# A change to a kernel

A Trainium2 kernel in raw Bass. Each change is traced through the code before it is run; then its result is given, and at the end why.

## The inputs

From the reference program:

~~~python
D_MODEL = 1024
BATCH = 1
SEQ = 256
DEPTH = 2
DEC_BATCH = 8
DEC_SEQ = 16
PAST_LEN = 512
CHUNK = 64
Q_BLOCK = 128
HEAD_DIM = 64
H_SB = 6
H_FOX = 6
H_DSA = 6
MIX_W = 6 * 64
IDX_HEADS = 4
IDX_DIM = 64
TOPK_MAX = 256
N_BRANCH = 3
D_FF = 2816
ROPE_THETA = 10000.0
EPS = 1e-6
FFN_RES = 0.5
N_MOD = 9
N_NORM = 6
SPLIT_SIZES = (3 * MIX_W, 3 * MIX_W, H_FOX, 3 * MIX_W, IDX_HEADS * IDX_DIM, IDX_DIM, IDX_HEADS, N_BRANCH * D_MODEL)
N_IN = 9 * MIX_W + H_FOX + IDX_HEADS * IDX_DIM + IDX_DIM + IDX_HEADS + N_BRANCH * D_MODEL
kernel_name = 'hybrid_streaming_sb_fox_dsa_step'
_drawn_inputs = setup_inputs
def setup_inputs(seed: int = 0) -> dict:
    key = jax.random.key(seed)
    ks = jax.random.split(key, 21)
    def nrm(k, shape):
        return jax.random.normal(k, shape, dtype=jnp.float32)
    kv_sb = (DEPTH, DEC_BATCH, PAST_LEN, H_SB, HEAD_DIM)
    kv_fox = (DEPTH, DEC_BATCH, PAST_LEN, H_FOX, HEAD_DIM)
    kv_dsa = (DEPTH, DEC_BATCH, PAST_LEN, H_DSA, HEAD_DIM)
    return {
        'x_prompt': nrm(ks[0], (BATCH, SEQ, D_MODEL)),
        'x_sample': nrm(ks[1], (DEC_BATCH, DEC_SEQ, D_MODEL)),
        'cache_sb_k': nrm(ks[2], kv_sb),
        'cache_sb_v': nrm(ks[3], kv_sb),
        'cache_fox_k': nrm(ks[4], kv_fox),
        'cache_fox_v': nrm(ks[5], kv_fox),
        'cache_fox_logf': jax.nn.log_sigmoid(1.0 + 0.5 * nrm(ks[6], (DEPTH, DEC_BATCH, PAST_LEN, H_FOX))),
        'cache_dsa_k': nrm(ks[7], kv_dsa),
        'cache_dsa_v': nrm(ks[8], kv_dsa),
        'cache_dsa_kidx': nrm(ks[9], (DEPTH, DEC_BATCH, PAST_LEN, IDX_DIM)),
        'c_prompt': nrm(ks[10], (BATCH, D_MODEL)),
        'c_sample': nrm(ks[11], (DEC_BATCH, D_MODEL)),
        'norm_g': 1.0 + 0.05 * nrm(ks[12], (DEPTH, N_NORM, D_MODEL)),
        'w_ada': nrm(ks[13], (DEPTH, D_MODEL, N_MOD * D_MODEL)) * (0.5 * D_MODEL ** -0.5),
        'b_ada': 0.02 * nrm(ks[14], (DEPTH, N_MOD * D_MODEL)),
        'ffn_w_in': nrm(ks[15], (DEPTH, 2, D_MODEL, 2 * D_FF)) * D_MODEL ** -0.5,
        'ffn_w_out': nrm(ks[16], (DEPTH, 2, D_FF, D_MODEL)) * D_FF ** -0.5,
        'w_in': nrm(ks[17], (DEPTH, D_MODEL, N_IN)) * D_MODEL ** -0.5,
        'b_forget': 1.0 + 0.1 * nrm(ks[18], (DEPTH, H_FOX)),
        'w_branch': nrm(ks[19], (DEPTH, N_BRANCH, MIX_W, D_MODEL)) * MIX_W ** -0.5,
        'w_out': nrm(ks[20], (DEPTH, D_MODEL, D_MODEL)) * D_MODEL ** -0.5,
    }
def setup_inputs(seed=0):
    import zlib
    import numpy as np
    out = dict(_drawn_inputs(seed))
    spreads = {}
    factors = {}
    for name, (base, spread) in spreads.items():
        noise = np.random.default_rng([zlib.crc32(name.encode()), seed]).standard_normal(out[name].shape)
        drawn = base * np.exp(spread * noise) if base else spread * noise
        out[name] = __import__('jax').numpy.asarray(drawn.astype(out[name].dtype))
    for name, factor in factors.items():
        out[name] = (out[name] * factor).astype(out[name].dtype)
    return out
~~~

## The kernel

This version passes the check below. Parts that the changes do not touch are left out, as marked.

~~~python
import concourse.bass as bass
from concourse import mybir
from contextlib import ExitStack, contextmanager
ALU = mybir.AluOpType
ACT = mybir.ActivationFunctionType
AXX = mybir.AxisListType.X
F32 = mybir.dt.float32
P = 128
D = 1024
KD = D // P
NPROMPT = 256
NB = 8
NT = 16
NSAMPLE = NB * NT
T = NPROMPT + NSAMPLE
TT = T // P
DEPTH = 2
PAST = 512
KEYS = PAST + NT
PC = PAST // P
NH = 6
HD = 64
NPAIR = NH // 2
MIX = NH * HD
NBR = 3
SB, FOX, DSA = range(NBR)
# ... lines 27 to 33 left out
TOPK_P = NPROMPT // 4
TOPK_S = KEYS // 4
NEG = -1e30
TAKEN = -3e38
COL_QKV = [0, 3 * MIX, 6 * MIX + NH]
COL_F = 6 * MIX
# ... lines 40 to 47 stand in the diff
U_IN = [N_ADA0, 0]
# ... lines 49 to 55 left out
UNITS = U_OUT[1] + N_OUT
# ... lines 57 to 62 stand in the diff
            return ctx.enter_context(nc.sbuf_tensor(name, [P, width], F32))
        def sem(name):
            return ctx.enter_context(nc.semaphore(name))
        X = sb("X", KD * T)[:, :].rearrange("p (k t) -> p k t", k=KD)
# ... lines 67 to 69 left out
        RING = sb("RING", 2 * 4096)
        QKT = sb("QKT", NBR * 2 * NPAIR * NPROMPT)[:, :].rearrange(
            "p (r i a t) -> p r i a t", r=NBR, i=2, a=NPAIR)
        QBLK = sb("QBLK", NBR * NPAIR * NB * 32)[:, :].rearrange(
            "p (r a b c) -> p r a b c", r=NBR, a=NPAIR, b=NB)
        OTR = sb("OT", NBR * NPAIR * T)
        OT = OTR[:, :].rearrange("p (g t) -> p g t", t=T)
# ... lines 77 to 79 left out
        MASKS = sb("MASKS", 3 * 2 * NPROMPT)[:, :].rearrange("p (r q k) -> p r q k", r=3, q=2)
        IDENT = sb("IDENT", P)
# ... lines 82 to 86 left out
        BSB = sb("BSB", KEYS)
# ... lines 88 to 92 left out
        DMB = sb("DMB", 2 * NPROMPT)[:, :].rearrange("p (q k) -> p q k", q=2)
        QC = sb("QC", 2 * 96)[:, :].rearrange("p (s c) -> p s c", s=2)
        OU = sb("OU", P)
        ST = sb("ST", 64)
# ... lines 97 to 101 left out
        def qr(off, n):
            return QR[:, off:off + n]
# ... lines 104 to 112 left out
        QK = qr(0, NBR * TT * 2 * MIX).rearrange("p (r t c) -> p r t c", r=NBR, t=TT)
        VT = qr(6912, NBR * TT * MIX).rearrange("p (r t c) -> p r t c", r=NBR, t=TT)
        QX = 10368
# ... lines 116 to 121 stand in the diff
        KI2 = OTR[:, o:o + TT * P].rearrange("p (t c) -> p t c", t=TT); o += TT * P
        KIC = OTR[:, o:o + PC * NB * HD].rearrange("p (c w) -> p c w", c=PC); o += PC * NB * HD
# ... lines 124 to 129 left out
        KITP = qr(o, NPROMPT); o += NPROMPT
        assert o <= 6912
# ... lines 132 to 143 stand in the diff
        def by_parity(ap, h, heads, width):
# ... lines 145 to 148 left out
        PS = ctx.enter_context(nc.psum_tensor("PS", [P, 8, 512], F32))
        g_s = nc.dram_tensor("scr_g_sample", (NB * NH, KEYS), F32, kind="Internal").ap()
        g_p = nc.dram_tensor("scr_g_prompt", (NH, NPROMPT), F32, kind="Internal").ap()
        m_s = nc.dram_tensor("scr_mask_sample", (NSAMPLE, KEYS), F32, kind="Internal").ap()
# ... lines 153 to 170 left out
        qk_ready, qk_free = sem("qk_ready"), sem("qk_free")
# ... lines 172 to 176 left out
        msk_ready, msk_stored = sem("msk_ready"), sem("msk_stored")
        s_ready, z_ready, e_ready = sem("ps_ready"), sem("pz_ready"), sem("pe_ready")
        p_done, pt_ready, pt_copied = sem("p_probs_ready"), sem("ppt_ready"), sem("ppt_copied")
        po_ready, po_copied = sem("ppo_ready"), sem("ppo_copied")
        k_full = [sem("k_full0"), sem("k_full1")]
        v_full = [sem("v_full0"), sem("v_full1")]
        k_used, o_ready, o_free = sem("k_used"), sem("o_ready"), sem("o_free")
        pv_ready, ou_ready = sem("pv_ready"), sem("ou_ready")
        kt_ready, kt_free = sem("kt_ready"), sem("kt_free")
# ... lines 186 to 192 stand in the diff
        block = ctx.enter_context(nc.Block())
        def settle(eng):
            eng.sem_inc(settled, 1)
        @contextmanager
        def loop(eng, start, end):
            settle(eng)
            with eng.Fori(start, end) as i:
                yield i
        def chained(eng, chain):
            n = [0]
            def begin():
                settle(eng)
                eng.sem_clear(chain)
                n[0] = 0
            def link(ins):
                n[0] += 1
                ins.then_inc(chain, 1)
                eng.wait_ge(chain, n[0])
            return begin, link
        def sample_cols(ap):
            return ap[:, :, NPROMPT:T].rearrange("p k (b t) -> p k b t", b=NB)
        @contextmanager
# ... lines 215 to 230 stand in the diff
                         t["x_prompt"].rearrange("o (t p) d -> p (o t) d", p=P)).then_inc(in_x, 16)
            sp.dma_start(qr(2048, 1024), t["x_sample"].rearrange("b t d -> (b t) d")).then_inc(in_x, 16)
# ... lines 233 to 235 left out
            sp.dma_start(IDENT[:, :], t["k_ident"]).then_inc(in_k, 16)
            sp.dma_start(ROPE, t["k_rope"]).then_inc(in_k, 16)
            sp.dma_start(BSB[0:96, :], t["k_bsb"]).then_inc(in_k, 16)
# ... lines 239 to 257 left out
            def swiglu_weights(l, f, before, beside=None):
# ... lines 259 to 283 left out
                with loop(sp, 1, 4) as mp:
                    sp.wait_ge(half_used, l * 8 + mp + 4 * f)
                    load(u, ffn_out(l, f, u, mp, 0))
                    sp.wait_ge(y_ready, l * 24 + mp * 2 + Y_BASE[f])
                    load(u + 1, ffn_out(l, f, u + 1, mp, 1))
            with sp.Fori(0, DEPTH) as l:
                sp.wait_ge(bg_free, l + 1)
                sp.dma_start(BGR[0:72, :], t["b_ada"][l].rearrange("(m p) -> m p", p=P)).then_inc(bg_full, 16)
                sp.dma_start(BGR[72:120, :], t["norm_g"][l].rearrange("n (k p) -> (n k) p", p=P)).then_inc(bg_full, 16)
                sp.dma_start(BF[:, :], t["b_forget"][bass.ds(l, 1), :].to_broadcast([P, NH])).then_inc(bf_full, 16)
# ... lines 294 to 337 left out
                sp.dma_start(g_s, GX[0:48, :]).then_inc(g_stored, 16)
                sp.wait_ge(g_ready, l * 2 + 2)
                sp.dma_start(g_p, RSTD[0:NH, 0:NPROMPT]).then_inc(g_stored, 16)
                def gates(g):
# ... lines 342 to 398 stand in the diff
                w = t["w_out"][l].rearrange("(k p) n -> p k n", p=P)
# ... lines 400 to 406 left out
        def _(pe):
# ... lines 408 to 411 left out
            for g in range(6):
                pe.wait_ge(xt_free, g + 1)
                for j in range(4):
                    k, tt = 4 * (g % 2) + j, g // 2
# ... lines 416 to 484 left out
            def swiglu_out(l, f):
                u = U_OUT[f]
                pe.wait_ge(gu_free, l * 44 + (22 * f + 24))
                with loop(pe, 0, 4) as mp:
                    for half in range(2):
                        full(l, u + half, mp)
                        w = ring((u + half) % 2, NFF // 2, 256)
                        for m in range(2):
                            if half == 0:
                                pe.wait_ge(y_free, l * 24 + mp * 2 + (Y_BASE[f] + m + 1))
                            for k in range(NFF // 2):
                                mm = pe.matmul(PS[:, m, 0:T], w[:, k, m * P:(m + 1) * P],
                                               HID[:, half * (NFF // 2) + k, :],
                                               start=(half == 0 and k == 0), stop=(half == 1 and k == NFF // 2 - 1))
                            if half == 1:
                                mm.then_inc(y_ready, 1)
                        if half == 0:
                            mm.then_inc(half_used, 1)
            with pe.Fori(0, DEPTH) as l:
                mean_square(l, 0)
                pe.wait_ge(bg_full, l * 32 + 32)
                pe.transpose(PS[:, 7, 0:120], BGR[0:120, :], IDENT[0:120, 0:120]).then_inc(bg_ready, 1)
                for a in range(N_ADA0):
# ... lines 508 to 538 left out
                def gate_tile(n, bank):
                    u = U_GATE + n // 3
                    if n % 3 == 0:
                        full(l, u)
                    if n >= 2 and bank < 4:
                        pe.wait_ge(gate_taken, l * 24 + n - 1)
                    w = ring(u % 2, KD, MIX)
                    for k in range(KD):
                        mm = pe.matmul(PS[:, bank, 0:T], w[:, k, (n % 3) * P:(n % 3 + 1) * P], H[:, k, :],
                                       start=(k == 0), stop=(k == KD - 1))
                    mm.then_inc(gate_ready, 1)
                for n in range(GATES[0]):
                    gate_tile(n, n % 2)
                pe.wait_ge(rope_done, l + 1)
# ... lines 553 to 560 stand in the diff
                            mm.then_inc(qk_ready, 1)
# ... lines 562 to 564 left out
                for tt in range(2):
                    pe.wait_ge(it_free, l * 8 + (tt + 1))
                    for a in range(2):
                        pe.transpose(PS[:, 5 + tt, a * P:(a + 1) * P], IDX[:, tt, a * P:(a + 1) * P], IDENT[:, :])
                    pe.transpose(PS[:, 5 + tt, 2 * P:3 * P], KI2[:, tt, :], IDENT[:, :]).then_inc(it_ready, 1)
# ... lines 570 to 574 left out
                pe.transpose(PS[:, 6, 0:P], KI2[:, 2, :], IDENT[:, :]).then_inc(it_ready, 1)
                pe.wait_ge(ki_full, l * 64 + 64)
                for bp in range(4):
                    pe.wait_ge(it_free, l * 8 + (5 + bp))
# ... lines 579 to 585 stand in the diff
# ... lines 586 to 591 left out
                for h in range(IH):
# ... lines 593 to 599 left out
                    if h in (1, 2):
                        pe.wait_ge(relu_ready, l * 6 + 1)
# ... lines 602 to 610 stand in the diff
# ... lines 611 to 618 left out
                for it in range(6):
# ... lines 620 to 637 left out
                    for h in range(NH):
                        for kt in range(2):
                            mm = pe.matmul(PS[64 * (h % 2):64 * (h % 2) + 64, 7, (h // 2) * P:(h // 2 + 1) * P],
                                           VT[:, r, kt, h * HD:(h + 1) * HD],
                                           PTP[:, (h % 2) * NPAIR + h // 2, kt, :],
# ... lines 643 to 699 stand in the diff
# ... lines 700 to 730 left out
        def _(act):
# ... lines 732 to 767 left out
            def take_y(l, i, base):
                for m in range(KD):
                    act.wait_ge(y_ready, l * 24 + (base + m + 1))
                    A(SQ[:, m, :], PS[:, m % 2, 0:T], ACT.Square).then_inc(sq_ready, 1)
                    A(Y[:, m, 0:NPROMPT], PS[:, m % 2, 0:NPROMPT], ACT.Identity, scale=MOD[:, (3 * i + 2) * KD + m, 0:1])
                    A(Y[:, m, NPROMPT:T], PS[:, m % 2, NPROMPT:T], ACT.Copy).then_inc(y_free, 1)
            with act.Fori(0, DEPTH) as l:
                squares_of_x(l, 0)
                rstd(l, 0)
                act.wait_ge(coef_ready, l * 2 + 1)
# ... lines 778 to 808 left out
                def take_gate(n, bank):
                    act.wait_ge(gate_ready, l * 24 + (n + 1))
                    A(G[:, n, :], PS[:, bank, 0:T], ACT.Sigmoid).then_inc(gate_taken, 1)
                act.wait_ge(p_free, l * 30 + 33)
                for name, r, src in (("sb_k", SB, QK), ("sb_v", SB, VT), ("fox_k", FOX, QK), ("fox_v", FOX, VT),
# ... lines 814 to 819 left out
                    act.dma_start(t[f"o_{name}_p"][l].rearrange("o (t p) h d -> p (o t) (h d)", p=P),
                                  src[:, r, 0:2, cols]).then_inc(stored, 16)
                    act.dma_start(t[f"o_{name}_s"][l].rearrange("b t h d -> (b t) (h d)"), src[:, r, 2, cols]).then_inc(stored, 16)
                act.dma_start(t["o_dsa_kidx_p"][l].rearrange("o (t p) d -> p (o t) d", p=P), IDX[:, 0:2, IH * HD:IH * HD + HD]).then_inc(kidx_stored, 16)
                act.dma_start(t["o_dsa_kidx_s"][l].rearrange("b t d -> (b t) d"), IDX[:, 2, IH * HD:IH * HD + HD]).then_inc(kidx_stored, 16)
# ... lines 825 to 835 stand in the diff
                                link(A(QBLK[0:64, r, :, :, 0:NT], src[0:64], ACT.Copy))
                                A(QBLK[64:128, r, :, :, NT:2 * NT], src[64:128], ACT.Copy).then_inc(qk_free, 1)
                            n += 1
                act.wait_ge(qip_zero, l + 1)
                for tt in range(2):
                    act.wait_ge(it_ready, l * 8 + (tt + 1))
                    begin()
                    link(A(QIT[:, :, tt * P:(tt + 1) * P], PS[:, 5 + tt, 0:2 * P].rearrange("p (a t) -> p a t", a=2), ACT.Copy))
                    A(KITP[:, tt * P:(tt + 1) * P], PS[:, 5 + tt, 2 * P:3 * P], ACT.Copy).then_inc(it_free, 1)
                act.wait_ge(it_ready, l * 8 + 3)
                begin()
                for par in range(2):
                    s = slice(64 * par, 64 * par + 64)
                    for h in range(IH):
                        dst = QIP[s, h, :].rearrange("p (i c) -> p i c", c=160)[:, :, NT * par:NT * par + NT]
                        src = PS[s, 5, h * P:(h + 1) * P].rearrange("p (i z t) -> p i z t", z=2, t=NT)[:, :, par, :]
# ... lines 852 to 857 left out
                src = PS[:, 6, 0:P].rearrange("p (i z t) -> p i z t", z=2, t=NT)
# ... lines 859 to 863 left out
                for n in range(6):
# ... lines 865 to 869 left out
                    else:
                        A(RL[:, 0:KEYS].rearrange("p (s k) -> p s k", s=2), PS[:, 4 + 2 * (n % 2):6 + 2 * (n % 2), 0:264],
                          ACT.Relu, scale=1 / 16).then_inc(relu_ready, 1)
# ... lines 873 to 880 stand in the diff
                    act.wait_ge(z_ready, l * 6 + (it + 1))
                    if r == SB:
# ... lines 883 to 892 left out
                    for g in range(3):
                        act.wait_ge(pt_ready, l * 18 + (3 * it + g + 1))
                        A(PTP[:, 2 * g:2 * g + 2, :, :], PS[:, 5 + (3 * it + g) % 2, :].rearrange("p (h k q) -> p h k q", h=2, k=2),
                          ACT.Copy).then_inc(pt_copied, 1)
# ... lines 897 to 922 stand in the diff
# ... lines 923 to 927 left out
            for g in range(6):
                act.wait_ge(xt_ready, 6 + g + 1)
                k0, tt = 4 * (g % 2), g // 2
# ... lines 931 to 936 left out
        def _(dve):
            begin, link = chained(dve, vch)
# ... lines 939 to 1038 left out
            def reverse_product(out, factors, zero):
# ... lines 1040 to 1055 stand in the diff
                begin()
                dve.wait_ge(bg_ready, l + 1)
                V.tensor_copy(BG[:, :], PS[:, 7, 0:120]).then_inc(bg_free, 1)
# ... lines 1059 to 1085 left out
                reverse_scan(GX[0:48, 0:KEYS - 1], GS[0:48, 1:KEYS], ZERO[0:48, 1:KEYS], 0).then_inc(g_ready, 1)
                link(V.memset(RSTD[0:NH, NPROMPT - 1:NPROMPT], 0.0))
                reverse_scan(RSTD[0:NH, 0:NPROMPT - 1], VAR[0:NH, 1:NPROMPT], ZERO[0:NH, 1:NPROMPT], 0).then_inc(g_ready, 1)
                dve.wait_ge(g_stored, l * 32 + 32)
                for tt in range(TT):
# ... lines 1091 to 1097 stand in the diff
                    link(V.tensor_copy(QI2[:, :, z * HD:(z + 1) * HD], IDX[:, 2, 0:IH * HD].rearrange("p (h d) -> p h d", h=IH)))
                dve.sem_inc(dup_ready, 1)
                V.memset(QIP, 0.0).then_inc(qip_zero, 1)
                for qt in range(2):
# ... lines 1102 to 1106 left out
                    for h in range(1, IH):
                        ins = V.scalar_tensor_tensor(out=ISC[:, 0:256], in0=by_parity(RL, h, IH, 256), scalar=w[:, h:h + 1],
                                                     in1=ISC[:, 0:256], op0=ALU.mult, op1=ALU.add)
# ... lines 1110 to 1116 stand in the diff
                begin()
# ... lines 1118 to 1131 stand in the diff
                    r, qt = it // 2, it % 2
                    begin()
# ... lines 1134 to 1136 left out
                    for z in range(2):
                        S = PS[:, 2 * z:2 * z + 2, :].rearrange("p b (h k) -> p (b h) k", h=2)[:, 0:NPAIR, :]
                        bias = (MASKS[:, 0, qt, :], None, DMB[:, qt, :])[r]
                        bias = GB[:, z::2, :] if r == FOX else bias[:, None, :].to_broadcast([P, NPAIR, NPROMPT])
# ... lines 1141 to 1144 left out
                    if r == SB:
# ... lines 1146 to 1149 left out
                        V.tensor_tensor(EP[:, :, 0:NPROMPT - 1], EP[:, :, 0:NPROMPT - 1], ZP[:, :, 0:NPROMPT - 1],
                                        ALU.mult).then_inc(p_done, 1)
                        dve.wait_ge(p_done, l * 6 + (it + 1))
                    else:
# ... lines 1154 to 1156 left out
                        link(V.reciprocal(ST[:, 16:16 + NH], ST[:, 8:8 + NH]))
                        V.tensor_tensor(EP, EP, ST[:, 16:16 + NH][..., None].to_broadcast([P, NH, NPROMPT]), ALU.mult).then_inc(p_done, 1)
# ... lines 1159 to 1222 stand in the diff
                    for n in range(NBR):
                        dve.wait_ge(br_ready, l * 24 + m * 3 + (n + 1))
                        g = G[:, m + n * KD, :]
                        dst = MG[:, m, :] if n == 0 else MGT
                        V.tensor_tensor(dst, PS[:, n, 0:T], g, ALU.mult).then_inc(br_free, 1)
# ... lines 1228 to 1278 left out
~~~

## The check

Each version is built for the chip and then run in the instruction-level simulator with its race detector on. The run must end, and the outputs must be finite and agree with the reference within bounds. A version can fail by a data race, a semaphore race, a deadlock, NaN or inf, wrong values, a read of memory that it has not written, or a refusal by the build. The simulator fills memory that was never written with NaN and refuses most reads of bytes that still belong to an earlier tile. The race detector takes semaphore waits and drains, with what follows from them, as order. Queue order serves between TensorE's matmuls and transposes, except in the row-tile case below; on another engine it does not order a compute instruction's write after an earlier compute instruction's read, whatever the distance. It also counts as data races, when nothing orders them, two engines on one PSUM bank and 32-partition quadrant, reads included; two matmuls from different row tiles of one tiling mode into one bank and quadrant; and two Pool instructions in which different Q7 cores both read or both write the same 16 partitions, the cores being counted from each operand's start partition. A wait on an engine's compute instruction covers its earlier compute instructions. Most reads of SBUF or PSUM bytes last written under another tensor's name are refused, padding included.

## Change 1, to the kernel above

~~~diff
--- before.py
+++ after.py
@@ -40,8 +40,10 @@
 COL_IDX = 9 * MIX + NH
 NIDX = IH * HD + HD + IH
 COL_GATE = COL_IDX + NIDX
-GATES = [6, 8, 9, 16]
-GATE_AT = [16, 18, 20, 21, 22, 23, 24]
+GATES = [6, 8, 9]
+GATE_AT = [9, 10, 11, 12, 13, 14, 15]
+GATE_STEP = {s: GATE_AT[6] + s for s in range(9)}
+ROUND_STEP = {s: 2 for s in range(8)}
 N_IN, N_OUT, N_PROJ, N_GATE, N_BRANCH, N_WOUT = 11, 8, 10, 8, 4, 2
 N_ADA = 18
 N_ADA0 = 6
@@ -57,6 +59,7 @@
 assert UNITS % 2 == 0
 Y_BASE = [0, 2 * KD, KD]
 NSTEP = NB * NBR
+assert TOPK_P % 8 == 0 and TOPK_S // 8 == 2 * NB
 def program(nc, t):
     with ExitStack() as ctx:
         def sb(name, width):
@@ -116,6 +119,9 @@
         GS, GX, LFC = qr(QX, KEYS), qr(QX + KEYS, KEYS), qr(QX + 2 * KEYS, PC * 48)
         RT = qr(QX, 2304)
         RL, ISC, WK = qr(QX, 1024), qr(QX + 1024, KEYS), qr(QX + 1024 + KEYS, KEYS)
+        KNT = [RING[:, 3072:4096], RING[:, 7168:8192]]
+        KNT = [KNT[r // 2][:, (r % 2) * MIX:(r % 2 + 1) * MIX].rearrange("p (a t) -> p a t", a=NPAIR) for r in range(NBR)]
+        WKS = RING[:, 7168 + MIX:7168 + MIX + KEYS]
         M8 = ST[:, 56:64]
         IDX = OTR[:, 0:TT * NIDX].rearrange("p (t c) -> p t c", t=TT)
         o = TT * NIDX
@@ -132,12 +138,13 @@
         ZP, EP, LP = (qr(i * 1536, 1536).rearrange("p (h k) -> p h k", h=NH) for i in range(3))
         PTP = qr(3 * 1536, 1536).rearrange("p (h k q) -> p h k q", h=NH, k=2)
         GB = qr(QX, 1536).rearrange("p (h k) -> p h k", h=NH)
-        KC = qr(0, 3840).rearrange("p (s c w) -> p s c w", s=2, c=PC + 1)
-        VC = qr(3840, 3840).rearrange("p (s c w) -> p s c w", s=2, c=PC + 1)
-        KT = qr(7680, NPAIR * KEYS).rearrange("p (a k) -> p a k", a=NPAIR)
-        o = 7680 + NPAIR * KEYS
-        ZS, ES0, ES1, LS, BFX, BDX = (qr(o + i * KEYS, KEYS) for i in range(6))
+        KC = qr(0, 3072).rearrange("p (s c w) -> p s c w", s=2, c=PC)
+        VC = qr(3072, 3840).rearrange("p (s c w) -> p s c w", s=2, c=PC + 1)
+        KT = qr(6912, NPAIR * KEYS).rearrange("p (a k) -> p a k", a=NPAIR)
+        o = 6912 + NPAIR * KEYS
+        ZS, ES0, ES1, LS, BX0, BX1 = (qr(o + i * KEYS, KEYS) for i in range(6))
         ES = (ES0, ES1)
+        BX = (BX0, BX1)
         PTS = qr(o + 6 * KEYS, 480).rearrange("p (c q) -> p c q", q=96)
         o += 6 * KEYS + 480
         assert o <= 12960
@@ -186,7 +193,7 @@
         qc_ready, ss_ready, zs_ready, es_ready = sem("qc_ready"), sem("ss_ready"), sem("zs_ready"), sem("es_ready")
         ps_ready = sem("sprobs_ready")
         st_ready, st_copied = sem("st_ready"), sem("st_copied")
-        bfx_full, bdx_full = sem("bfx_full"), sem("bdx_full")
+        bx_full = [sem("bx_full0"), sem("bx_full1")]
         gate_ready, gate_taken = sem("gate_ready"), sem("gate_taken")
         br_ready, br_free, mg_ready = sem("br_ready"), sem("br_free"), sem("mg_ready")
         out_ready, out_stored = sem("out_ready"), sem("out_stored")
@@ -215,16 +222,6 @@
         def by_two(eng, start, end):
             with loop(eng, start // 2, end // 2) as half:
                 yield half * 2
-        def sweep(eng, step):
-            step(0, 0)
-            step(0, 1)
-            with by_two(eng, 0, NB - 2) as b0:
-                for j in range(2, 8):
-                    step(b0, j)
-            for j in range(2, 6):
-                step(NB - 2, j)
-        def has(b0, j):
-            return not isinstance(b0, int) or 0 <= b0 * NBR + j < NSTEP
         @block.sync
         def _(sp):
             sp.dma_start(qr(0, 2048).rearrange("p (t d) -> p t d", t=2),
@@ -342,57 +339,61 @@
                     u = U_GATE + g
                     sp.wait_ge(gate_ready, l * 24 + 3 * (g - 1))
                     load(u, by_k(u, w, COL_GATE + g * MIX, MIX))
-                for g in range(2, 7):
+                for g in range(2, 4):
                     gates(g)
                 sp.wait_ge(g_stored, l * 32 + 32)
                 sp.wait_ge(is_done, l + 1)
                 sp.dma_start(GB, g_p.rearrange("(o h) k -> o h k", o=1).to_broadcast([P, NH, NPROMPT])).then_inc(gb_full, 16)
-                sp.wait_ge(msk_ready, l * 3 + 3)
-                sp.dma_start(m_s, WK).then_inc(msk_stored, 16)
-                gates(7)
+                gates(4)
                 sp.wait_ge(stored, l * 208 + 208)
                 settle(sp)
                 sp.wait_ge(po_copied, l * 6 + 6)
-                sp.wait_ge(msk_stored, l * 16 + 16)
                 settle(sp)
-                def load_keys(b0, j):
-                    b, r = b0 + j // 3, j % 3
-                    st = l * NSTEP + b0 * 3 + j
+                def load_keys(s):
+                    r, b = divmod(s, NB)
                     ck = t[("cache_sb_k", "cache_fox_k", "cache_dsa_k")[r]]
-                    nk = t[("o_sb_k_s", "o_fox_k_s", "o_dsa_k_s")[r]]
-                    sp.wait_ge(k_used, st + 1)
+                    sp.wait_ge(k_used, l * NSTEP + s + 1)
                     settle(sp)
-                    sp.dma_start(KC[:, j % 2, 0:PC, :],
-                                 ck[l, b].rearrange("(c p) h d -> p c (h d)", p=P)).then_inc(k_full[j % 2], 16)
-                    sp.dma_start(KC[0:NT, j % 2, PC, :], nk[l, b].rearrange("t h d -> t (h d)")).then_inc(k_full[j % 2], 16)
+                    sp.dma_start(KC[:, s % 2, :, :],
+                                 ck[l, b].rearrange("(c p) h d -> p c (h d)", p=P)).then_inc(k_full[s % 2], 16)
                     if r != SB:
-                        sp.wait_ge(zs_ready, st)
+                        sp.wait_ge(zs_ready, l * NSTEP + s + 1)
                         settle(sp)
                     for h in range(NH):
                         if r == FOX:
-                            sp.dma_start(BFX[h * NT:(h + 1) * NT, :],
-                                         g_s[bass.ds(b * NH + h, 1), :].to_broadcast([NT, KEYS])).then_inc(bfx_full, 16)
+                            sp.dma_start(BX[s % 2][h * NT:(h + 1) * NT, :],
+                                         g_s[b * NH + h:b * NH + h + 1, :].to_broadcast([NT, KEYS])).then_inc(bx_full[s % 2], 16)
                         if r == DSA:
-                            sp.dma_start(BDX[h * NT:(h + 1) * NT, :],
-                                         m_s[bass.ds(b * NT, NT), :]).then_inc(bdx_full, 16)
-                def load_step(b0, j):
-                    b, r = b0 + j // 3, j % 3
-                    if has(b0, j + 1):
-                        load_keys(b0, j + 1)
+                            sp.dma_start(BX[s % 2][h * NT:(h + 1) * NT, :],
+                                         m_s[b * NT:(b + 1) * NT, :]).then_inc(bx_full[s % 2], 16)
+                def load_step(s):
+                    r, b = divmod(s, NB)
+                    if s + 1 == 2 * NB:
+                        sp.wait_ge(msk_stored, l * 16 + 16)
+                        settle(sp)
+                    if s + 1 < NSTEP:
+                        load_keys(s + 1)
                     cv = t[("cache_sb_v", "cache_fox_v", "cache_dsa_v")[r]]
                     nv = t[("o_sb_v_s", "o_fox_v_s", "o_dsa_v_s")[r]]
-                    sp.wait_ge(pv_ready, l * NSTEP + b0 * 3 + (j + 1))
+                    sp.wait_ge(pv_ready, l * NSTEP + s + 1)
                     settle(sp)
-                    sp.dma_start(VC[:, j % 2, 0:PC, :],
-                                 cv[l, b].rearrange("(c p) h d -> p c (h d)", p=P)).then_inc(v_full[j % 2], 16)
-                    sp.dma_start(VC[0:NT, j % 2, PC, :], nv[l, b].rearrange("t h d -> t (h d)")).then_inc(v_full[j % 2], 16)
-                load_keys(0, 0)
-                sweep(sp, load_step)
+                    sp.dma_start(VC[:, s % 2, 0:PC, :],
+                                 cv[l, b].rearrange("(c p) h d -> p c (h d)", p=P)).then_inc(v_full[s % 2], 16)
+                    sp.dma_start(VC[0:NT, s % 2, PC, :], nv[l, b].rearrange("t h d -> t (h d)")).then_inc(v_full[s % 2], 16)
+                load_keys(0)
+                for s in range(NSTEP):
+                    load_step(s)
+                    if s in GATE_STEP and GATE_STEP[s] % 3 == 0 and GATE_STEP[s] // 3 + 1 < N_GATE and s:
+                        gates(GATE_STEP[s] // 3 + 1)
+                    if s == NB:
+                        sp.wait_ge(msk_ready, l * 3 + 3)
+                        sp.dma_start(m_s, WKS).then_inc(msk_stored, 16)
                 w = t["w_branch"][l].rearrange("n (k p) d -> p (n k) d", p=P)
                 for i in range(N_BRANCH):
                     u = U_BRANCH + i
                     if i < 2:
                         sp.wait_ge(gate_ready, l * 24 + 21 + 3 * i)
+                        sp.wait_ge(msk_stored, l * 16 + 16)
                     else:
                         sp.wait_ge(br_ready, l * 24 + 6 * (i - 1))
                     load(u, by_k(u, w, i * 256, 256, k=9))
@@ -553,8 +554,8 @@
                 n = 0
                 for r in range(NBR):
                     for tt in range(TT):
-                        for i in range(2 if tt < 2 else 1):
-                            pe.wait_ge(qk_free, l * 15 + (n + 1))
+                        for i in range(2):
+                            pe.wait_ge(qk_free, l * 18 + (n + 1))
                             for a in range(NPAIR):
                                 mm = pe.transpose(PS[:, 3 + n % 2, a * P:(a + 1) * P],
                                                   QK[:, r, tt, i * MIX + a * P:i * MIX + (a + 1) * P], IDENT[:, :])
@@ -579,7 +580,7 @@
                     for c in range(PC):
                         mm = pe.transpose(PS[:, 5 + bp % 2, c * P:(c + 1) * P], KIC[:, c, bp * P:(bp + 1) * P], IDENT[:, :])
                     mm.then_inc(it_ready, 1)
-                pe.wait_ge(qk_free, l * 15 + 17)
+                pe.wait_ge(qk_free, l * 18 + 20)
                 pe.wait_ge(gate_taken, l * 24 + GATES[0])
                 pe.wait_ge(it_free, l * 8 + 4)
                 for qt in range(2):
@@ -602,9 +603,7 @@
                         for n in range(GATES[h - 1], GATES[h]):
                             gate_tile(n, n % 2)
                 pe.wait_ge(relu_ready, l * 6 + 6)
-                for n in range(GATES[2], GATES[3]):
-                    gate_tile(n, n % 2)
-                pe.wait_ge(gate_taken, l * 24 + GATES[3])
+                pe.wait_ge(gate_taken, l * 24 + GATES[2])
                 def prompt_scores(it):
                     r, qt = it // 2, it % 2
                     if it:
@@ -643,57 +642,65 @@
                                            start=(kt == 0), stop=(kt == 1))
                     mm.then_inc(po_ready, 1)
                 pe.wait_ge(po_copied, l * 6 + 6)
-                def turn(b0, j):
-                    s = j % 2
-                    pe.wait_ge(k_full[s], l * (NSTEP * 16) + b0 * 48 + 32 * (j // 2 + 1))
-                    pe.wait_ge(kt_free, l * NSTEP + b0 * 3 + (j + 1))
+                def turn(s):
+                    pe.wait_ge(k_full[s % 2], l * (NSTEP * 8) + 16 * (s // 2 + 1))
+                    pe.wait_ge(kt_free, l * NSTEP + s + 1)
                     for a in range(NPAIR):
                         for c in range(PC):
-                            pe.transpose(PS[:, a, c * P:(c + 1) * P], KC[:, s, c, a * P:(a + 1) * P], IDENT[:, :])
-                    for a in range(NPAIR):
-                        mm = pe.transpose(PS[:, 3, a * NT:(a + 1) * NT], KC[0:NT, s, PC, a * P:(a + 1) * P], IDENT[0:NT, 0:NT])
+                            mm = pe.transpose(PS[:, a, c * P:(c + 1) * P], KC[:, s % 2, c, a * P:(a + 1) * P], IDENT[:, :])
                     mm.then_inc(kt_ready, 1)
-                def output(b0, j):
-                    pe.wait_ge(ou_ready, l * NSTEP + b0 * 3 + (j + 2))
+                def output(s):
+                    pe.wait_ge(ou_ready, l * NSTEP + s + 2)
                     settle(pe)
                     pe.transpose(PS[:, 7, P:P + 96], OU[0:96, :], IDENT[0:96, 0:96]).then_inc(o_ready, 1)
-                def probs_and_values(b0, j):
-                    st = l * NSTEP + b0 * 3 + j
-                    pe.wait_ge(ps_ready, st + 1)
+                def turn_probs(s):
+                    if s < NB:
+                        pe.wait_ge(ps_ready, l * NB + s + 1)
+                    else:
+                        pe.wait_ge(es_ready, l * NSTEP + s + 1)
+                    pe.wait_ge(st_copied, l * NSTEP + s)
                     for c in range(PC):
-                        pe.transpose(PS[:, 6, c * 96:(c + 1) * 96], ES[j % 2][0:96, c * P:(c + 1) * P], IDENT[0:96, 0:96])
-                    pe.transpose(PS[0:NT, 6, 384:480], ES[j % 2][0:96, PAST:KEYS], IDENT[0:96, 0:96]).then_inc(st_ready, 1)
-                    pe.wait_ge(v_full[j % 2], l * (NSTEP * 16) + b0 * 48 + 32 * (j // 2 + 1))
-                    pe.wait_ge(ou_ready, st + 1)
-                    pe.wait_ge(o_free, st + 1)
-                    pe.wait_ge(st_copied, st + 1)
+                        pe.transpose(PS[:, 6, c * 96:(c + 1) * 96], ES[s % 2][0:96, c * P:(c + 1) * P], IDENT[0:96, 0:96])
+                    pe.transpose(PS[0:NT, 6, 384:480], ES[s % 2][0:96, PAST:KEYS], IDENT[0:96, 0:96]).then_inc(st_ready, 1)
+                def values(s):
+                    pe.wait_ge(v_full[s % 2], l * (NSTEP * 16) + 32 * (s // 2 + 1))
+                    pe.wait_ge(ou_ready, l * NSTEP + s + 1)
+                    pe.wait_ge(o_free, l * NSTEP + s + 1)
+                    pe.wait_ge(st_copied, l * NSTEP + s + 1)
                     for c in range(PC + 1):
                         n = P if c < PC else NT
                         for a in range(NPAIR):
                             mm = pe.matmul(PS[32 * a:32 * a + 32, 7, 0:P], PTS[0:n, c, a * 32:(a + 1) * 32],
-                                           VC[0:n, j % 2, c, a * P:(a + 1) * P], start=(c == 0), stop=(c == PC))
+                                           VC[0:n, s % 2, c, a * P:(a + 1) * P], start=(c == 0), stop=(c == PC))
                     mm.then_inc(pv_ready, 1)
-                def step(b0, j):
-                    st = l * NSTEP + b0 * 3 + j
-                    pe.wait_ge(kt_free, st + 2)
-                    pe.wait_ge(qc_ready, st + 1)
-                    pe.wait_ge(zs_ready, st + 2)
+                def step(s):
+                    pe.wait_ge(kt_free, l * NSTEP + s + 2)
+                    pe.wait_ge(qc_ready, l * NSTEP + s + 1)
+                    pe.wait_ge(zs_ready, l * NSTEP + s + 2)
                     for half in range(2):
                         for a in range(NPAIR):
-                            mm = pe.matmul(PS[32 * a:32 * a + 32, 4 + half, 0:264], QC[:, j % 2, a * 32:(a + 1) * 32],
+                            mm = pe.matmul(PS[32 * a:32 * a + 32, 4 + half, 0:264], QC[:, s % 2, a * 32:(a + 1) * 32],
                                            KT[:, a, half * 264:(half + 1) * 264], start=True, stop=True)
                     mm.then_inc(ss_ready, 1)
-                    if has(b0, j + 1):
-                        turn(b0, j + 1)
-                    if has(b0, j - 2):
-                        output(b0, j - 2)
-                    if has(b0, j - 1):
-                        probs_and_values(b0, j - 1)
-                turn(0, 0)
-                sweep(pe, step)
-                output(NB - 2, 4)
-                probs_and_values(NB - 2, 5)
-                output(NB - 2, 5)
+                    if s + 1 < NSTEP:
+                        turn(s + 1)
+                    if s >= 1:
+                        turn_probs(s - 1)
+                    if s in GATE_STEP:
+                        n = GATE_STEP[s]
+                        pe.wait_ge(gate_taken, l * 24 + n)
+                        gate_tile(n, 3)
+                    if s >= 2:
+                        output(s - 2)
+                    if s >= 1:
+                        values(s - 1)
+                turn(0)
+                for s in range(NSTEP):
+                    step(s)
+                output(NSTEP - 2)
+                turn_probs(NSTEP - 1)
+                values(NSTEP - 1)
+                output(NSTEP - 1)
                 pe.wait_ge(o_free, l * 24 + 24 + 1)
                 for i in range(N_BRANCH):
                     full(l, U_BRANCH + i)
@@ -825,11 +832,13 @@
                 n = 0
                 for r in range(NBR):
                     for tt in range(TT):
-                        for i in range(2 if tt < 2 else 1):
-                            act.wait_ge(qk_ready, l * 15 + (n + 1))
+                        for i in range(2):
+                            act.wait_ge(qk_ready, l * 18 + (n + 1))
                             src = PS[:, 3 + n % 2, 0:MIX].rearrange("p (a t) -> p a t", a=NPAIR)
                             if tt < 2:
                                 A(QKT[:, r, i, :, tt * P:(tt + 1) * P], src, ACT.Copy).then_inc(qk_free, 1)
+                            elif i:
+                                A(KNT[r], src, ACT.Copy).then_inc(qk_free, 1)
                             else:
                                 src = src.rearrange("p a (b t) -> p a b t", b=NB)
                                 begin()
@@ -873,8 +882,6 @@
                     if n in (1, 2):
                         for g in range(GATES[n - 1], GATES[n]):
                             take_gate(g, g % 2)
-                for n in range(GATES[2], GATES[3]):
-                    take_gate(n, n % 2)
                 for it in range(6):
                     r = it // 2
                     begin()
@@ -897,26 +904,31 @@
                     act.wait_ge(po_ready, l * 6 + (it + 1))
                     A(OT[:, 3 * r:3 * r + 3, (it % 2) * P:(it % 2 + 1) * P],
                       PS[:, 7, 0:MIX].rearrange("p (a q) -> p a q", a=NPAIR), ACT.Copy).then_inc(po_copied, 1)
-                def turned_keys(b0, j):
-                    act.wait_ge(kt_ready, l * NSTEP + b0 * 3 + (j + 1))
+                def turned_keys(s):
+                    r, b = divmod(s, NB)
+                    act.wait_ge(kt_ready, l * NSTEP + s + 1)
                     act.sem_inc(k_used, 1)
                     link(A(KT[:, :, 0:PAST], PS[:, 0:NPAIR, :], ACT.Copy))
-                    A(KT[:, :, PAST:KEYS], PS[:, 3, 0:NPAIR * NT].rearrange("p (a t) -> p a t", a=NPAIR), ACT.Copy).then_inc(kt_free, 1)
-                def step(b0, j):
-                    st = l * NSTEP + b0 * 3 + j
-                    e = ES[j % 2]
+                    A(KT[:, :, PAST:KEYS], KNT[r][:, :, b * NT:(b + 1) * NT], ACT.Copy).then_inc(kt_free, 1)
+                def step(s):
+                    e = ES[s % 2]
+                    p = s % 2
                     begin()
-                    if has(b0, j + 1):
-                        turned_keys(b0, j + 1)
-                    act.wait_ge(zs_ready, st + 3)
-                    if j % 3 == SB:
+                    if s + 1 < NSTEP:
+                        turned_keys(s + 1)
+                    act.wait_ge(zs_ready, l * NSTEP + s + 3)
+                    if s < NB:
                         link(A(LS[0:96, :], ZS[0:96, :], ACT.Sigmoid, scale=-1.0))
                         A(e[0:96, :], ZS[0:96, :], ACT.Sigmoid).then_inc(es_ready, 1)
                     else:
-                        A(e[0:96, :], ZS[0:96, :], ACT.Exp, bias=ST[0:96, 0:1], accum_out=ST[0:96, 8:9]).then_inc(es_ready, 1)
-                begin()
-                turned_keys(0, 0)
-                sweep(act, step)
+                        A(e[0:96, :], ZS[0:96, :], ACT.Exp, bias=ST[0:96, p:p + 1],
+                          accum_out=ST[0:96, 8 + p:9 + p]).then_inc(es_ready, 1)
+                    if s in GATE_STEP:
+                        take_gate(GATE_STEP[s], 3)
+                begin()
+                turned_keys(0)
+                for s in range(NSTEP):
+                    step(s)
                 take_y(l, 1, Y_BASE[2])
                 rstd(l, 3)
                 squares_of_x(l, 2)
@@ -1040,16 +1052,10 @@
                 return V.tensor_tensor_scan(out[:, ::-1], factors[:, ::-1], zero[:, ::-1], 1.0, ALU.mult, ALU.add)
             def reverse_scan(out, terms, more, n):
                 return V.tensor_tensor_scan(out[:, ::-1], terms[:, ::-1], more[:, ::-1], 0.0, ALU.add, ALU.add)
-            def choose(keys, rounds, rest):
+            def choose(keys, rounds):
                 w = WK[:, 0:keys]
-                with loop(dve, 0, rounds) as _:
-                    begin()
+                for _ in range(rounds):
                     link(V.max(M8, w))
-                    link(V.match_replace(w, M8, w, TAKEN))
-                begin()
-                if rest:
-                    link(V.max(M8, w))
-                    link(V.memset(M8[:, rest:8], TAKEN))
                     link(V.match_replace(w, M8, w, TAKEN))
             with dve.Fori(0, DEPTH) as l:
                 sums(l, 0)
@@ -1091,7 +1097,7 @@
                     rotate(QK[:, DSA, tt, :], 2 * NH, tt)
                     rotate(IDX[:, tt, 0:5 * HD], 5, tt)
                 dve.sem_inc(rope_done, 1)
-                dve.wait_ge(qk_free, l * 15 + 17)
+                dve.wait_ge(qk_free, l * 18 + 20)
                 dve.wait_ge(stored, l * 208 + 208)
                 for z in range(2):
                     link(V.tensor_copy(KI2[:, :, z * HD:(z + 1) * HD], IDX[:, :, IH * HD:(IH + 1) * HD]))
@@ -1110,7 +1116,7 @@
                         link(ins)
                     dve.sem_inc(relu_free, 1)
                     link(V.tensor_tensor(WK[:, 0:256], ISC[:, 0:256], MASKS[:, 2, qt, :], ALU.add))
-                    choose(NPROMPT, TOPK_P // 8, TOPK_P % 8)
+                    choose(NPROMPT, TOPK_P // 8)
                     V.tensor_scalar(DMB[:, qt, :], WK[:, 0:256], TAKEN / 2, NEG, ALU.is_gt, ALU.mult).then_inc(msk_ready, 1)
                     dve.wait_ge(msk_ready, l * 3 + (qt + 1))
                 w = IDX[:, 2, (IH + 1) * HD:]
@@ -1118,14 +1124,11 @@
                 for h in range(IH):
                     dve.wait_ge(relu_ready, l * 6 + (3 + h))
                     if h == 0:
-                        link(V.tensor_scalar(WK, RL[:, 0:KEYS], w[:, 0:1], None, ALU.mult))
+                        link(V.tensor_scalar(WKS, RL[:, 0:KEYS], w[:, 0:1], None, ALU.mult))
                     else:
-                        link(V.scalar_tensor_tensor(out=WK, in0=RL[:, 0:KEYS], scalar=w[:, h:h + 1], in1=WK,
+                        link(V.scalar_tensor_tensor(out=WKS, in0=RL[:, 0:KEYS], scalar=w[:, h:h + 1], in1=WKS,
                                                     op0=ALU.mult, op1=ALU.add))
                     dve.sem_inc(relu_free, 1)
-                choose(KEYS, TOPK_S // 8, TOPK_S % 8)
-                V.tensor_scalar(WK, WK, TAKEN / 2, NEG, ALU.is_gt, ALU.mult).then_inc(msk_ready, 1)
-                dve.wait_ge(msk_ready, l * 3 + 3)
                 dve.wait_ge(kidx_stored, l * 32 + 32)
                 dve.sem_inc(is_done, 1)
                 for it in range(6):
@@ -1159,64 +1162,80 @@
                         dve.wait_ge(p_done, l * 6 + (it + 1))
                 dve.wait_ge(po_copied, l * 6 + 6)
                 dve.wait_ge(gate_taken, l * 24 + 24)
-                def output(b0, j):
-                    b, r = b0 + j // 3, j % 3
-                    dve.wait_ge(o_ready, l * NSTEP + b0 * 3 + (j + 1))
+                def output(s):
+                    r, b = divmod(s, NB)
+                    dve.wait_ge(o_ready, l * NSTEP + s + 1)
                     src = PS[:, 7, P:P + 96].rearrange("p (a c) -> p a c", a=NPAIR)
-                    o = OT[:, 3 * r:3 * r + 3, bass.ds(b * NT + NPROMPT, NT)]
+                    o = OT[:, 3 * r:3 * r + 3, b * NT + NPROMPT:(b + 1) * NT + NPROMPT]
                     V.tensor_copy(o[0:64], src[0:64, :, 0:NT])
                     V.tensor_copy(o[64:128], src[64:128, :, NT:2 * NT]).then_inc(o_free, 1)
-                def turned_probs(b0, j):
-                    dve.wait_ge(st_ready, l * NSTEP + b0 * 3 + (j + 1))
+                def turned_probs(s):
+                    dve.wait_ge(st_ready, l * NSTEP + s + 1)
                     V.tensor_copy(PTS[:, 0:PC, :], PS[:, 6, 0:384].rearrange("p (c q) -> p c q", q=96))
                     V.tensor_copy(PTS[0:NT, PC, :], PS[0:NT, 6, 384:480]).then_inc(st_copied, 1)
-                def output_rows(b0, j):
-                    dve.wait_ge(pv_ready, l * NSTEP + b0 * 3 + (j + 3))
-                    V.tensor_copy(OU[0:96, :], PS[0:96, 7, 0:P]).then_inc(ou_ready, 1)
-                def queries(b0, j):
-                    b, r = b0 + j // 3, j % 3
-                    V.tensor_copy(QC[:, j % 2, :].rearrange("p (a c) -> p a c", a=NPAIR), QBLK[:, r, :, b, :]).then_inc(qc_ready, 1)
-                def step(b0, j):
-                    b, r = b0 + j // 3, j % 3
-                    st = l * NSTEP + b0 * 3 + j
-                    e = ES[j % 2]
+                def output_rows(s):
+                    p = s % 2
+                    dve.wait_ge(pv_ready, l * NSTEP + s + 3)
+                    if s < NB:
+                        V.tensor_copy(OU[0:96, :], PS[0:96, 7, 0:P]).then_inc(ou_ready, 1)
+                    else:
+                        link(V.reciprocal(ST[0:96, 16 + p:17 + p], ST[0:96, 8 + p:9 + p]))
+                        V.tensor_scalar(OU[0:96, :], PS[0:96, 7, 0:P], ST[0:96, 16 + p:17 + p], None, ALU.mult).then_inc(ou_ready, 1)
+                def queries(s):
+                    r, b = divmod(s, NB)
+                    V.tensor_copy(QC[:, s % 2, :].rearrange("p (a c) -> p a c", a=NPAIR), QBLK[:, r, :, b, :]).then_inc(qc_ready, 1)
+                def choose_some(first, n):
+                    for i in range(first, first + n):
+                        link(V.max(M8, WKS))
+                        if i == TOPK_S // 8:
+                            link(V.memset(M8[:, TOPK_S % 8:8], TAKEN))
+                        link(V.match_replace(WKS, M8, WKS, TAKEN))
+                def step(s):
+                    r = s // NB
+                    e = ES[s % 2]
+                    p = s % 2
                     begin()
-                    dve.wait_ge(ss_ready, st + 1)
-                    if r == FOX:
-                        dve.wait_ge(bfx_full, l * (NB * 96) + b * 96 + 96)
-                    if r == DSA:
-                        dve.wait_ge(bdx_full, l * (NB * 96) + b * 96 + 96)
-                    bias = (BSB, BFX, BDX)[r][0:96, :].rearrange("p (s k) -> p s k", s=2)
+                    dve.wait_ge(ss_ready, l * NSTEP + s + 1)
+                    if r != SB:
+                        dve.wait_ge(bx_full[s % 2], l * (NB * 96) + ((s - NB) // 2 + 1) * 96)
+                    bias = (BSB if r == SB else BX[s % 2])[0:96, :].rearrange("p (s k) -> p s k", s=2)
                     link(V.scalar_tensor_tensor(out=ZS[0:96, :].rearrange("p (s k) -> p s k", s=2), in0=PS[0:96, 4:6, 0:264],
                                                 scalar=SCALE, in1=bias, op0=ALU.mult, op1=ALU.add))
                     if r == FOX:
                         link(V.tensor_tensor(ZS[0:96, PAST:KEYS], ZS[0:96, PAST:KEYS], MFOX[0:96, :], ALU.add))
                     if r != SB:
-                        link(V.tensor_reduce(ST[0:96, 0:1], ZS[0:96, :], AXX, ALU.max, negate=True))
+                        link(V.tensor_reduce(ST[0:96, p:p + 1], ZS[0:96, :], AXX, ALU.max, negate=True))
                     dve.sem_inc(zs_ready, 1)
-                    if has(b0, j + 1):
-                        queries(b0, j + 1)
-                    if has(b0, j - 2):
-                        output(b0, j - 2)
-                    if has(b0, j - 1):
-                        turned_probs(b0, j - 1)
-                    dve.wait_ge(es_ready, st + 1)
+                    if s + 1 < NSTEP:
+                        queries(s + 1)
+                    if s >= 1:
+                        turned_probs(s - 1)
                     if r == SB:
+                        dve.wait_ge(es_ready, l * NSTEP + s + 1)
                         link(reverse_product(ZS[0:96, 0:KEYS - 1], LS[0:96, 1:KEYS], ZERO[0:96, 1:KEYS]))
                         V.tensor_tensor(e[0:96, 0:KEYS - 1], e[0:96, 0:KEYS - 1], ZS[0:96, 0:KEYS - 1], ALU.mult).then_inc(ps_ready, 1)
+                    if s in ROUND_STEP:
+                        choose_some(2 * s, ROUND_STEP[s])
+                    if s == NB:
+                        choose_some(2 * NB, 1)
+                        V.tensor_scalar(WKS, WKS, TAKEN / 2, NEG, ALU.is_gt, ALU.mult).then_inc(msk_ready, 1)
+                    if s >= 2:
+                        output(s - 2)
+                    if s >= 1:
+                        output_rows(s - 1)
+                    if r == SB:
+                        dve.wait_ge(ps_ready, l * NB + s + 1)
                     else:
-                        link(V.reciprocal(ST[0:96, 16:17], ST[0:96, 8:9]))
-                        V.tensor_scalar(e[0:96, :], e[0:96, :], ST[0:96, 16:17], None, ALU.mult).then_inc(ps_ready, 1)
-                    if has(b0, j - 1):
-                        output_rows(b0, j - 1)
-                    dve.wait_ge(ps_ready, st + 1)
-                begin()
-                queries(0, 0)
-                sweep(dve, step)
-                output(NB - 2, 4)
-                turned_probs(NB - 2, 5)
-                output_rows(NB - 2, 5)
-                output(NB - 2, 5)
+                        dve.wait_ge(es_ready, l * NSTEP + s + 1)
+                begin()
+                queries(0)
+                for s in range(NSTEP):
+                    step(s)
+                begin()
+                output(NSTEP - 2)
+                turned_probs(NSTEP - 1)
+                output_rows(NSTEP - 1)
+                output(NSTEP - 1)
                 dve.wait_ge(o_free, l * 24 + 25)
                 with loop(dve, 0, KD) as m:
                     begin()
~~~

### Trace

1. Hunks, in order.
 - Constants: `GATES` becomes `[6, 8, 9]`, `GATE_AT` becomes 9..15, `GATE_STEP` and `ROUND_STEP` are new, plus an assert.
 - Buffers: `KNT` and `WKS` are views of `RING`; `KC` shrinks to 4 chunks; `VC`, `KT` and `ZS`.. shift; `BX` replaces `BFX`/`BDX`. Semaphores: `bx_full[2]`.
 - `sweep` and `has` are removed.
 - SP: gate loads are regrouped, and keys, biases and values load per unrolled step `s`, r-major.
 - PE: 18 QK transposes per layer, gates 9..23 moved later, step functions rewritten, gate tiles on bank 3.
 - ACT: `KNT` copies, step gates, `ST` columns by parity.
 - DVE: `choose` unrolled, sample top-k spread over steps 0..8, normalisation moved into `output_rows`.

2. Constants by hand. `GATE_AT[6]` = 15, so `GATE_STEP` = {0:15, 1:16, ..., 8:23}. The groups before the prompt attention cover gates 0..8, since `GATES[2]` = 9. The prompt part that uses `GATE_AT` is left out; its list spans 9..15, so gates 9..14 belong there. The total is 9 + 6 + 9 = 24, as `gate_taken, l * 24 + 24` expects. Top-k: `TOPK_S` = 528 // 4 = 132, 132 // 8 = 16 = 2 * 8, and the assert holds. `TOPK_P` = 64 gives 8 rounds with no rest.

3. Buffers. Does `KNT` fit behind gate weights? A gate unit is read as `ring(u % 2, KD, MIX)`, 8 * 384 = 3072 columns, so slot tails are 3072..4096 and 7168..8192. `KNT[0]` and `KNT[1]` take 3072..3840, `KNT[2]` 7168..7552, `WKS` 7552..8080, all inside. The branch loads are 9 * 256 = 2304 columns, below the tail. `KC` is 2 * 4 * 384 = 3072, `VC` ends at 3072 + 3840 = 6912, and `KT` ends at 6912 + 1584 = 8496. Six rows of 528 and 480 more give 12144, under 12960.

4. QK counts. Loops give 3 * 3 * 2 = 18 transposes per layer; PE waits `l * 18 + (n + 1)` and the closing wait is 20. The old form was 15 and 17, so two credits are given beforehand, and 18 + 2 = 20 agrees. The new branch `elif i: A(KNT[r], src, ...).then_inc(qk_free, 1)` increments once per transpose. `KNT` has shape (128, 3, 128), as `src` has. `qk_ready` supplies the order after PE's earlier reads of the ring.

5. Gate weights: is every unit loaded? `gate_tile` does `u = U_GATE + n // 3` and `if n % 3 == 0: full(l, u)`. So units 0..7 are needed, at n = 0, 3, 6, 9, 12, 15, 18, 21. The old SP code calls `gates(2)` to `gates(6)` and then `gates(7)`, which means units 0 and 1 are loaded in lines left out.
 The new SP code calls `gates` in these places only:
 - `for g in range(2, 4): gates(g)` gives 2 and 3.
 - `gates(4)` after the `GB` load.
 - in the step loop, `if s in GATE_STEP and GATE_STEP[s] % 3 == 0 and GATE_STEP[s] // 3 + 1 < N_GATE and s:`.
 Running that condition: s = 0 has 15 % 3 == 0 and would ask for 15 // 3 + 1 = 6, but `and s` is 0, so nothing is loaded. s = 1 and 2 have 16 and 17, not multiples. s = 3 has 18, so `gates(7)` is called. s = 4 and 5 give none. s = 6 has 21, and 21 // 3 + 1 = 8 is not below 8. So the loop contributes unit 7 only. Units 5 and 6 are never loaded in the printed stream, and the hunk is contiguous from the body of `gates` to the branch loads, so no omitted line lies between.

6. Do gates 0..14 run without those units? Gates 9..11 use unit 3, loaded after `gate_ready` 6. Gates 12..14 use unit 4, loaded after `gate_ready` 3 * 3 = 9, which gates 0..8 provide. The `is_done` wait before it depends on index work and not on gates 9 up. The prompt part therefore completes and `po_copied` reaches 6.

7. What happens at step 0 on PE? `step(0)` issues the score matmuls, `turn(1)`, and then `n = GATE_STEP[0]` = 15; `pe.wait_ge(gate_taken, l * 24 + 15)` is satisfiable by gates 0..14. `gate_tile(15, 3)` reaches `full(l, U_GATE + 5)`. The bodies of `full` and `load` are left out, but `ring(u % 2, ...)` shows two alternating slots, and `full` names the unit. The next load into that slot's parity is unit 7, by `gates(7)`.
 That load waits `gate_ready, l * 24 + 18`, which needs gates 15, 16 and 17, all behind PE's wait. SP also has to pass `load_step(3)` first, whose `load_keys(4)` and `pv_ready` counts need PE steps past step 0. PE waits for SP and SP waits for PE.

8. Could another load satisfy the count early? The branch loads come after the whole step loop and wait `gate_ready, l * 24 + 21`. The sync queue is in program order, so nothing passes the blocked wait. Were `full` to have slack, gate 15 would use unit 3's old weights; the passing code loads each unit exactly once and supplies no such slack in the printed lines.

9. Remaining places. Biases: `bx_full[s % 2]` expects `((s - 8) // 2 + 1) * 96`; s = 8 gives 96, s = 22 gives 8 * 96 = 768 = `NB * 96`. Six DMAs of 16 per step make 96, so the total agrees. `k_full` per layer: 12 steps of 16 = 192 = `NSTEP * 8`. `v_full`: 12 * 32 = 384 = `NSTEP * 16`.

10. Mask. `choose_some(2 * s, 2)` for s = 0..7 covers rounds 0..15, and `choose_some(16, 1)` memsets `M8[:, 4:8]` before its replace, leaving 4 values: 132 in all. The `m_s` store waits `msk_ready` 3, and `load_step(15)` waits `msk_stored` before the first DSA bias load. The branch loads wait `msk_stored` too. Each DVE link is chained by a wait.

11. Normalisation. `ST[0:96, 8 + p]` is written by ACT at step s with p = s % 2, read in `output_rows(s - 1)`, helper argument s - 1, whose parity matches, after `es_ready` of that step was awaited at the end of the step before. This closes.

12. Weighing. The buffer moves, bias counts and mask rounds hold in the printed lines. The gate loads do not: units 5 and 6 have no load, and on every schedule PE's wait for unit 5 at step 0 of layer 0 has no increment that can come first. No race was found ahead of it. The forecast is a hang in the first layer's sample loop.

Verdict before the run: it deadlocks (chance of passing: 4 in 100).

### Result

The version deadlocked.

~~~text
DeadlockException: Deadlock detected!
simulate(): machine quiescent with 5 timeline(s) still parked — deadlock:
  Core 0: ACT waits for PE, PE waits for DVE, DVE waits for ACT.
  The program has branches, so an instruction said to be still to come may never run.
  Core 0: ACT is stuck at I-6076 (EventSemaphore, just before kernel.py:911): kt_ready (Sem187) is 1 and must be >= 2. PE I-3322 (Matmult, kernel.py:650) adds 1 on each pass of its loop, and PE is stuck in that loop at I-9888; 23 more instructions would add to it.
  Core 0: PE is stuck at I-9888 (FusedRegOps, just before kernel.py:682): qc_ready (Sem189) is 0 and must be >= 1. DVE I-7210 (TensorCopy, kernel.py:1186) would add 1, but comes 2 instructions after I-7208, where DVE is stuck; 23 more instructions would add to it.
  Core 0: DVE is stuck at I-7208 (EventSemaphore, just before kernel.py:212): gate_taken (Sem199) is 15 and must be >= 24. ACT I-5735 (Activation, kernel.py:818) adds 1 on each pass of its loop, and ACT is stuck in that loop at I-6076; 23 more instructions would add to it.
  Core 0: PL is stuck at I-8123 (EventSemaphore): barrier_Pool_Activation_PE_DVE_SP_gather (Sem96) is 0 and must be >= 4. ACT I-8114 (Drain, just after kernel.py:946) would add 1, but comes 283 instructions after I-6076, where ACT is stuck; 3 more instructions would add to it.
  ... the rest is left out
~~~

## Trying a fix

DVE stands at gate_taken 15 against 24, the wait before its sample loop. Layer 0 has taken 9 + 6 = 15 gates; `GATE_STEP` moved 15..23 into ACT's steps 0..8. DVE never reaches queries(0), so PE lacks qc_ready 1; ACT, its kt_ready at 1, lacks turn(1), which follows those scores. Step 2 accepted the total without placing this wait. DVE must pass on 15 and wait for 24 before reading `G`; waiting for 24 at the branch loop leaves the steps free. Step 5's finding holds behind it: printed SP calls load units 2, 3, 4, 7, while gates 15 and 18 call for 5 and 6. Their loads wait for gate_ready 12 and 15, both reached in prompt attention, so they belong after gates(4); `and s` then rightly skips unit 6.

~~~diff
--- before.py
+++ after.py
@@ -345,5 +345,6 @@
                 sp.wait_ge(is_done, l + 1)
                 sp.dma_start(GB, g_p.rearrange("(o h) k -> o h k", o=1).to_broadcast([P, NH, NPROMPT])).then_inc(gb_full, 16)
-                gates(4)
+                for g in range(4, 7):
+                    gates(g)
                 sp.wait_ge(stored, l * 208 + 208)
                 settle(sp)
@@ -1162,5 +1163,5 @@
                         dve.wait_ge(p_done, l * 6 + (it + 1))
                 dve.wait_ge(po_copied, l * 6 + 6)
-                dve.wait_ge(gate_taken, l * 24 + 24)
+                dve.wait_ge(gate_taken, l * 24 + GATE_AT[6])
                 def output(s):
                     r, b = divmod(s, NB)
@@ -1238,4 +1239,5 @@
                 output(NSTEP - 1)
                 dve.wait_ge(o_free, l * 24 + 25)
+                dve.wait_ge(gate_taken, l * 24 + 24)
                 with loop(dve, 0, KD) as m:
                     begin()
~~~

The first wait now needs only gates 0..14, and all 24 are awaited before DVE multiplies by `G`. Units 2..6 load before the sample loop and unit 7 after step 3, when gates 15..17 can have freed its slot. Gate loads end at column 3072, clear of `KNT` and `WKS`. The risk is in left-out helpers, in prompt gate placement, or in a race the hang hid; the printed counts for keys, values and biases agree. Chance of passing: 77 in 100.

The patched version passed the check.

The pass confirms that the three hunks suffice together; the patched version was not run on a chip. It cures the fault: gates 15 to 23 stay in the sample steps. No run tested the load hunk alone. The forecast's "Gate loads end at column 3072" holds for the first slot; in the second they end at 7168, where `KNT[2]` begins, still clear of it and of `WKS`. No printed sample step on DVE reads `G`, so the early wait on 15 could likely be dropped.

## Why change 1 failed

The rule comes from the code and the message: a wait cannot stand ahead of work that the instructions meant to meet it need. Before the change all 24 gates were taken by the end of the prompt part, so DVE's early wait could be met, and it also ordered the reads of `G`. A chip would hang too; the Trainium skill's page on debugging hangs lists unsatisfiable semaphore waits as a cause.

The trace in hindsight. The forecast was right, but by another cause. The trace blamed the missing loads of units 5 and 6; the run stops earlier.

Step 2 accepted the total, "as `gate_taken, l * 24 + 24` expects", and never asked where DVE waits for it.

Step 7 is false in "`step(0)` issues the score matmuls, `turn(1)`": PE is stuck on `qc_ready` at 0. So is its closing "PE waits for SP and SP waits for PE": the message gives a cycle of ACT, PE and DVE. Step 12 rests its forecast on "PE's wait for unit 5 at step 0", which PE does not reach in this run.

Step 5's count holds: the printed loads skip 5 and 6, and the patched version adds both. The hang they would cause alone is not run. Steps 7 and 8 leaned on the left-out body of `full`. `gate_taken` at 15 confirms step 6 as far as the gates go.

To carry over. When producers of a counted semaphore are moved later in a kernel, find every wait on that count on all engines and check that none stands before work the moved producers themselves need.
